# A change to a kernel

A Trainium2 kernel in raw Bass. Each change is traced through the code before it is run; then its result is given, and at the end why.

## The inputs

From the reference program:

~~~python
D_MODEL = 1024
BATCH = 1
SEQ = 256
DEPTH = 1
HEAD_DIM = 64
N_HEADS_MOBA = 8
N_HEADS_SB = 8
D_MOBA = N_HEADS_MOBA * HEAD_DIM
D_SB = N_HEADS_SB * HEAD_DIM
MOBA_BLOCK = 256
MOBA_TOP_K = 3
Q_CHUNK = 128
ROPE_THETA = 500000.0
ROPE_DIM = HEAD_DIM // 4
D_FF = 2816
FFN_RES = 0.5
EPS = 1e-6
D_IN = 3 * D_MOBA + 3 * D_SB + 2 * D_MODEL
NEG = -1e30
DEPTH_2 = 2
CHUNK = 64
N_MEM = 256
A_GROUPS = 4
A_GROUP_DIM = 128
A_WIDTH = A_GROUPS * A_GROUP_DIM
A_BLOCK = 128
FOX_HEADS = 8
FOX_HEAD_DIM = 64
FOX_WIDTH = FOX_HEADS * FOX_HEAD_DIM
Q_BLOCK = 128
POOL_WINDOWS = (2, 4, 8, 16)
POOL_GROUP_DIM = 128
POOL_WIDTH = len(POOL_WINDOWS) * POOL_GROUP_DIM
CONV_WIDTH = 512
CONV_K = 3
MIX_WIDTH = 1024
EVEN_IN = 2 * A_WIDTH + 3 * FOX_WIDTH + FOX_HEADS
ODD_IN = POOL_WIDTH + 3 * CONV_WIDTH
XA_HEADS = 4
XA_HEAD_DIM = 128
XA_WIDTH = XA_HEADS * XA_HEAD_DIM
D_FF_2 = -(-(8 * D_MODEL) // (3 * 256)) * 256
N_EVEN = (DEPTH_2 + 1) // 2
N_ODD = DEPTH_2 // 2
def setup_inputs(seed=0):
    out = dict(first_inputs(seed))
    for name, value in second_inputs(seed + 1).items():
        if name != "x":
            out[name + "_2"] = value
    return out
def setup_inputs(seed=0):
    import zlib
    import numpy as np
    out = dict(_drawn_inputs(seed))
    spreads = {}
    factors = {'b_gate': 8.0,
     'g_xa_2': 8.0,
     'g_mem_2': 5.558,
     'xa_gq_2': 8.0,
     'xa_gk_2': 8.0,
     'e_g_qn_2': 5.912,
     'e_g_kn_2': 5.207,
     'o_s_pool_2': 2.95}
    for name, (base, spread) in spreads.items():
        noise = np.random.default_rng([zlib.crc32(name.encode()), seed]).standard_normal(out[name].shape)
        drawn = base * np.exp(spread * noise) if base else spread * noise
        out[name] = __import__('jax').numpy.asarray(drawn.astype(out[name].dtype))
    for name, factor in factors.items():
        out[name] = (out[name] * factor).astype(out[name].dtype)
    return out
~~~

## The kernel

This version passes the check below. Parts that the changes do not touch are left out, as marked.

~~~python
from contextlib import ExitStack
import numpy as np
import concourse.bass as bass
from concourse import mybir
from concourse.alu_op_type import AluOpType as ALU
F32 = mybir.dt.float32
F32R = mybir.dt.float32r
I32 = mybir.dt.int32
U16 = mybir.dt.uint16
ACT = mybir.ActivationFunctionType
AX = mybir.AxisListType
P = 128
T = 256
NT = T // P
D = 1024
KT = D // P
FF = 2816
FC = 256
NFC = FF // FC
NEG = -1e30
EPS = 1e-6
ROPE_HALF = 8
POOL_WINDOWS = (2, 4, 8, 16)
UNIT = 1024
# ... lines 25 to 30 stand in the diff
          ("xq0", 4), ("xo0", 4), ("ffn2", 66), ("o_in", 16), ("o_out", 8), ("xq1", 4), ("xo1", 4), ("ffn3", 66)]
FIRST = {}
TOTAL = 0
for _name, _count in STREAM:
    FIRST[_name] = TOTAL
    TOTAL += _count
NFFN = 2 * NRAW
# ... lines 38 to 66 left out
def shape_constants():
    idx = np.arange(P)
    ident = np.eye(P, dtype=np.float32)
# ... lines 70 to 95 left out
def two_block_kernel(nc, d, out):
    ctx = ExitStack()
    with ctx:
        def sb(name, shape, dt=F32):
            return ctx.enter_context(nc.sbuf_tensor("sb_" + name, shape, dt))
        def sem(name):
            return ctx.enter_context(nc.semaphore(name))
        raw = sb("raw", [P, NRAW, UNIT])
        wh = sb("wh", [P, NSPLIT, UNIT], F32R)
        wl = sb("wl", [P, NSPLIT, UNIT], F32R)
        x = sb("x", [P, NT, D])
        aTh = sb("aTh", [P, KT, T], F32R)
        aTl = sb("aTl", [P, KT, T], F32R)
# ... lines 109 to 123 left out
        ident = sb("ident", [P, P])
        tri = sb("tri", [P, P])
        ones = sb("ones", [P, 384])
# ... lines 127 to 135 left out
        ssq = sb("ssq", [P, 24])
# ... lines 137 to 159 left out
        gf = gates[:, :, :].rearrange("p t c -> p (t c)")
        final_gain = zf[:, 0:D]
        gvB = z[:, 1, 5, :]
        raws = [raw[:, i, :] for i in range(NRAW)]
        for t, m in ((0, 2), (0, 4), (1, 2)):
            raws.append(z[:, t, m:m + 2, :].rearrange("p m c -> p (m c)"))
        mem_x = gf[:, 0:NT * D].rearrange("p (t c) -> p t c", t=NT)
        kTm = [gf[:, D * l:D * l + D].rearrange("p (h t) -> p h t", h=4) for l in range(2)]
        memT = gf[:, NT * D:].rearrange("p (k t) -> p k t", k=KT)
# ... lines 169 to 175 stand in the diff
        planesT = probs[:, 3, :].bitcast(U16)
        hT = probsT[:, 0, :].rearrange("p (k t) -> p k t", k=2)
        hT_halves = probsT[:, 0, :].bitcast(U16).rearrange("p (k t r h) -> p h k t r", k=2, t=NT, h=2)
        soft = shared[:, 0:768].rearrange("p (s c) -> p s c", s=2)
# ... lines 180 to 191 left out
        bank = [ctx.enter_context(nc.psum_tensor(f"bank{i}", [P, 512], F32)) for i in range(8)]
        def kview(ap):
            return ap.rearrange("(k p) n -> p k n", p=P)
        ffn_w = [tuple(kview(d[n][l]) for n in names) for names, l in (
# ... lines 196 to 201 left out
        FFN_FIRST_BANK = [2, 4, 2, 2]
# ... lines 203 to 206 left out
        MEM1_FILL = 4
        AFTER_OUT = (2, 4, 5, 7, 8)
        loaded = [sem(f"loaded{i}") for i in range(NFFN)]
# ... lines 210 to 221 stand in the diff
        first_low = sem("first_low")
        x_ready = sem("x_ready")
        x_pre = sem("x_pre")
        xt_psum = sem("xt_psum")
        a_high = sem("a_high")
        a_low = sem("a_low")
        ssq_done = sem("ssq_done")
# ... lines 229 to 255 left out
        ident_in = sem("ident_in")
# ... lines 257 to 344 left out
        xv = d["x"][0].rearrange("(t p) c -> p t c", p=P)
        block = ctx.enter_context(nc.Block())
        @block.sync
        def _(sp):
# ... lines 349 to 352 left out
            def free_raw(u, c=0):
                if not isinstance(c, int):
                    sp.wait_ge(low_done, u - NFFN + 1 + 6 * c)
                    return
                u += 6 * c
                if BEFORE[u] is not None:
                    sp.wait_ge(low_done, BEFORE[u] + 1)
                if u in Z_FREE:
                    sp.wait_ge(units_used, Z_FREE[u])
            def load_square(u, w, k0, n0):
                free_raw(u)
                for j in range(2):
                    sp.dma_start(raws[SLOT[u]][:, 512 * j:512 * j + 512],
                                 w[:, k0 + j, n0:n0 + 512]).then_inc(loaded[SLOT[u]], 16)
# ... lines 367 to 369 left out
            def load_quarters(u, w):
                for i, (kq, h) in enumerate(QUARTERS):
                    free_raw(u + i)
                    for j in range(2):
                        dst = raws[SLOT[u + i]][:, 512 * j:512 * j + 512].rearrange("p (k n) -> p k n", k=2)
                        k0 = 4 * kq + 2 * j
                        sp.dma_start(dst, w[:, k0:k0 + 2, 256 * h:256 * h + 256]).then_inc(loaded[SLOT[u + i]], 16)
            def load_gate_up(u, f, i, chunk, c=0):
                free_raw(u, c)
                dst = raws[SLOT[u]].rearrange("p (k g n) -> p g k n", k=2, g=2)
                for g in range(2):
                    sp.dma_start(dst[:, g], ffn_w[f][g][:, 2 * i:2 * i + 2, bass.ds(FC * chunk, FC)])\
                      .then_inc(loaded[SLOT[u]], 16)
            def load_down(u, f, k, c=0):
                free_raw(u, c)
                for j in range(2):
                    sp.dma_start(raws[SLOT[u]][:, 512 * j:512 * j + 512],
                                 ffn_w[f][2][:, bass.ds(k, 1), 512 * j:512 * j + 512])\
# ... lines 388 to 422 stand in the diff
            for m, n0 in enumerate(W_IN_COLS):
                load_chunk(FIRST["w_in"] + 4 * m, w_in, n0)
            for n in range(2):
# ... lines 426 to 437 left out
            for m, n0 in enumerate(E_IN_COLS):
                load_chunk(FIRST["e_in"] + 4 * m, e_in, n0)
# ... lines 440 to 457 left out
            for n in range(2):
                for t in range(NT):
                    sp.wait_ge(x_ready, 32 + 2 * n + t + 1)
                    sp.dma_start(ov[:, t, 512 * n:512 * n + 512], x[:, t, 512 * n:512 * n + 512])\
                      .then_inc(stored, 16)
            sp.wait_ge(stored, 64)
        @block.gpsimd
        def _(pool):
            links = [0]
            def link(ins):
                links[0] += 1
                ins.then_inc(pool_chain, 1)
                pool.wait_ge(pool_chain, links[0])
            pool.memset(zeros[:].bitcast(F32), 0.0).then_inc(const_set, 1)
            pool.memset(half_neg[:], -0.5).then_inc(const_set, 1)
            pool.memset(wf_hl_flat[:, 16 * KT:].bitcast(F32), 0.0).then_inc(const_set, 1)
            pool.memset(ones[:], 1.0).then_inc(const_set, 1)
            pool.wait_ge(const_set, 4)
            def token_rstd(stat, n):
                pool.wait_ge(ssq_done, 2 * (n + 1))
                c = slice(2 * stat, 2 * stat + 2)
                link(pool.tensor_scalar(msq[:, c], ssq[:, c], 1.0 / D, EPS, ALU.mult, ALU.add))
                pool.tensor_tensor(rstd[:, c], msq[:, c], half_neg[:, 0:2], ALU.pow).then_inc(rstd_ready, 1)
            def head_rstd(n, slot, count, width, scaled=False):
                pool.wait_ge(hssq_done, n + 1)
                a, b = (1.0, width * EPS) if scaled else (1.0 / width, EPS)
# ... lines 484 to 494 stand in the diff
                           allow_slow_non_contiguous=True).then_inc(pos_in, 16)
            fr = d["c_inv_freq"]
            pool.dma_start(invf[:], bass.AP(fr.tensor, fr.offset, [[0, P], [1, ROPE_HALF]])).then_inc(pos_in, 16)
# ... lines 498 to 500 left out
            link(pool.tensor_copy(pos_f[:], pos_i[:]))
            for t in range(NT):
                ins = pool.tensor_scalar(ang[:, t, :], invf[:], pos_f[:, t:t + 1], None, ALU.mult)
            link(ins)
            MAGIC = 1.5 * 2.0 ** 23
            for _ in range(2):
                link(pool.tensor_scalar(turn[:], ang[:], float(1.0 / (2.0 * np.pi)), MAGIC, ALU.mult, ALU.add))
                link(pool.tensor_scalar(turn[:], turn[:], MAGIC, None, ALU.subtract))
                link(pool.tensor_copy(turn_h[:], turn[:]))
                link(pool.tensor_tensor(turn_l[:], turn[:], turn_h[:].bitcast(F32), ALU.subtract))
# ... lines 511 to 517 left out
            for i in range(4):
                pool.wait_ge(units_used, 30 + 6 * i)
                pool.dma_start(gates[:, 0, 512 * i:512 * i + 512], bass.AP(bg.tensor, bg.offset + 512 * i, [[0, P], [1, 512]]))\
                    .then_inc(bias_in, 16)
            pool.wait_ge(units_used, 54)
            pool.dma_start(tri[:], d["c_tri"]).then_inc(consts_in, 16)
            pool.dma_start(causal[:], d["c_causal"]).then_inc(consts_in, 16)
            pool.wait_ge(units_used, 60)
# ... lines 526 to 528 left out
            pool.tensor_scalar(turn_p[:], turn_p[:], -1.0, float(np.pi / 2), ALU.mult, ALU.add).then_inc(cos_arg, 1)
# ... lines 530 to 537 left out
            for i in range(4):
                pool.wait_ge(units_used, FIRST["ffn1"] + 9 + 6 * i)
                pool.dma_start(memT[:, 2 * i:2 * i + 2, :], d["h_memT"][:, 2 * i:2 * i + 2, :]).then_inc(memt_in, 16)
                pool.wait_ge(units_used, FIRST["ffn1"] + 12 + 6 * i)
                pool.dma_start(mem_x[:, :, 256 * i:256 * i + 256], mv[:, :, 256 * i:256 * i + 256]).then_inc(mem_in, 16)
            for i in range(2):
                pool.wait_ge(units_used, FIRST["ffn1"] + 36 + 6 * i)
                pool.dma_start(final_gain[:, 512 * i:512 * i + 512], bass.AP(fn.tensor, fn.offset + 512 * i, [[0, P], [1, 512]]))\
                    .then_inc(fin_in, 16)
            pool.wait_ge(units_used, FIRST["ffn1"] + 48)
# ... lines 548 to 571 left out
        def _(act):
            links = [0]
            def link(ins):
                links[0] += 1
                ins.then_inc(act_chain, 1)
                act.wait_ge(act_chain, links[0])
            def copy(dst, src, scale=1.0):
                return act.activation(dst, src, ACT.Copy, scale=scale)
            def split(u, c=0):
                u = u + LEAD
                if isinstance(c, int):
                    u, c = u + 6 * c, 0
                    if u >= TOTAL:
                        return
                act.wait_ge(loaded[SLOT[u]], 32 * NTH[u] + 32 * c)
                if u >= NSPLIT:
                    act.wait_ge(units_used, u - NSPLIT + 1 + 6 * c)
                copy(wh[:, u % NSPLIT, :], raws[SLOT[u]]).then_inc(high_done, 1)
            def splits(u, n):
                for i in range(n):
                    split(u + i)
            def xt_high_pair(norm, g):
                col = NORM_FILL[norm][1]
                act.wait_ge(xt_psum, 4 * (norm - 1) + g + 1)
                for j in range(2):
                    copy(aTh[:, 2 * g + j, :], bank[6 + g % 2][:, T * j:T * j + T],
                         vecs[:, col + 2 * g + j:col + 2 * g + j + 1]).then_inc(a_high, 1)
# ... lines 599 to 605 stand in the diff
            def token_ssq(stat, src):
                for t in range(NT):
                    junk_free()
                    squares[0] += 1
                    act.activation(junk[:], src[:, t, :], ACT.Square,
                                   accum_out=ssq[:, 2 * stat + t:2 * stat + t + 1]).then_inc(ssq_done, 1)
# ... lines 612 to 617 left out
            def ffn(f, tail=None):
# ... lines 619 to 623 left out
                def ht_step(n, dst):
                    act.wait_ge(ht_psum, 2 * f + n)
                    copy(dst, bank[6][:, :]).then_inc(ht_high, 1)
# ... lines 627 to 631 left out
                def turned_step(c):
                    act.wait_ge(hT_joined, (NFC - 2) * f + c)
                    copy(hTh[:, :, :], hT).then_inc(ht_high, 1)
                def turn_hidden():
                    act.dma_start_transpose(planesT.rearrange("p (b r) -> p b r", r=P), planes).then_inc(planes_turned, 16)
                def body(c, turned, tail_chunk=False):
# ... lines 638 to 642 left out
                    act.wait_ge(units_used, u + 8 + 6 * c)
# ... lines 644 to 655 left out
                        splits(u - 2, 2)
                    xt_high(norm, 1)
                split(u)
                if f > 0:
# ... lines 660 to 669 stand in the diff
                    body(c, True)
                body(NFC - 2, True, True)
                ht_step(2, aTh[:, 6:8, :])
# ... lines 673 to 704 stand in the diff
            xt_high(1, 1)
            split(u0)
            token_ssq(1, x)
# ... lines 708 to 714 left out
            def qt_evac(at, k, scale):
                act.wait_ge(at.qt_psum, 2 * k + 1)
                copy(qkT[:, k, 0:2, :], bank[QT_BANKS[k]][:, :], scale).then_inc(at.qt_evac_a, 1)
            def mix_high(m):
                act.wait_ge(units_used, u0 + 4 * m + 4)
                copy(z[:, 0, m, :], bank[W_IN_BANKS[m]][:, :], rs(1, 0)).then_inc(mix_evac_a, 1)
# ... lines 721 to 743 left out
            def pt_step(at, i, width, src=bank[6]):
# ... lines 745 to 747 left out
                copy(probsT[:, i % 2, 0:width], src[:, 0:width]).then_inc(at.pt_evac, 1)
            def y_step(at, i, kt0):
# ... lines 750 to 753 left out
                copy(yTh[:, kt0 + j, :], bank[7][:, T * (j % 2):T * (j % 2) + T]).then_inc(at.y_high, 1)
# ... lines 755 to 800 left out
            def merged_high(half):
                for g in (2 * half, 2 * half + 1):
                    act.wait_ge(mgt_psum, g + 1)
                    copy(yTh[:, 2 * g:2 * g + 2, :], bank[MERGED_BANKS[g]][:, :]).then_inc(mgt_high, 1)
# ... lines 805 to 808 left out
            def memory_high():
                act.wait_ge(memt_in, 64)
                for k in range(KT):
                    col = COL["g_mem_2"] + k
                    copy(yTh[:, k, :], memT[:, k, :], vecs[:, col:col + 1]).then_inc(m0_high, 1)
# ... lines 814 to 819 left out
            def evac(n_units, bank_, stat, dst, done, func=ACT.Copy, tiles=(0,)):
                act.wait_ge(units_used, n_units)
# ... lines 822 to 825 left out
            def head_squares(src, done, dst=junk[:]):
# ... lines 827 to 832 left out
                act.activation(dst.rearrange("p (t c) -> p t c", t=NT), src, ACT.Square).then_inc(sq_done, 1)
# ... lines 834 to 841 left out
            copy(wf_hl[:, :, 0:8], wf[:, :, :]).then_inc(wf_high, 1)
# ... lines 843 to 886 left out
            def memory_high_1(i):
                act.wait_ge(units_used, u0 + 17 + i)
                for k in (2 * i, 2 * i + 1):
                    col = COL["g_mem_2"] + KT + k
                    copy(aTh[:, k, :], memT[:, k, :], vecs[:, col:col + 1]).then_inc(a_high, 1)
# ... lines 892 to 897 left out
            for g in range(2):
                act.wait_ge(ya_psum, g + 1)
                copy(yTh[:, 2 * g:2 * g + 2, :], bank[6 + g][:, :]).then_inc(ya_high, 1)
# ... lines 901 to 911 left out
            def cross(l):
# ... lines 913 to 919 left out
                for h in range(2):
                    act.wait_ge(units_used, u + 3 + h)
                    c = slice(256 * h, 256 * h + 256)
                    copy(z[:, 0, 0, c], bank[4 - 4 * h][:, 0:256], rs(norm, 0)).then_inc(even_evac_a, 1)
# ... lines 924 to 927 left out
                for i in range(7):
# ... lines 929 to 940 left out
                    if 3 <= i:
                        act.wait_ge(at.pv_psum, 4 * l + i - 2)
                        copy(yTh[:, i - 3, :], bank[XA_Y_BANKS[(i - 3) % 2]][:, 0:T]).then_inc(at.y_high, 1)
# ... lines 944 to 956 left out
            copy(poolT[:, 0:2, :], bank[4][:, :]).then_inc(pool_evac[0], 1)
# ... lines 958 to 967 left out
            copy(xgT[:, 0:2, 2:258], bank[4][:, :]).then_inc(xgt_evac[0], 1)
# ... lines 969 to 971 left out
            for g in range(2):
                act.wait_ge(yd_ready, g + 1)
                copy(yTh[:, 4 + 2 * g:6 + 2 * g, :], convT[:, 2 * g:2 * g + 2, :]).then_inc(yd_high, 1)
# ... lines 975 to 978 left out
        def _(dve):
            links = [0]
            def link(ins):
                links[0] += 1
                ins.then_inc(dve_chain, 1)
                dve.wait_ge(dve_chain, links[0])
            def rs(stat, t):
                return rstd[:, 2 * stat + t:2 * stat + t + 1]
            def split(u, c=0):
                u = u + LEAD
                if isinstance(c, int):
                    u, c = u + 6 * c, 0
                    if u >= TOTAL:
                        return
                dve.wait_ge(high_done, u + 1 + 6 * c)
                dve.tensor_tensor(wl[:, u % NSPLIT, :], raws[SLOT[u]],
                                  wh[:, u % NSPLIT, :].bitcast(F32), ALU.subtract).then_inc(low_done, 1)
            def splits(u, n):
                for i in range(n):
                    split(u + i)
            def xt_low_pair(norm, g):
                fill, col = NORM_FILL[norm]
                dve.wait_ge(a_high, 8 * fill + 2 * g + 2)
                for j in range(2):
                    k = 2 * g + j
                    dve.scalar_tensor_tensor(aTl[:, k, :], bank[6 + g % 2][:, T * j:T * j + T],
                                             vecs[:, col + k:col + k + 1], aTh[:, k, :].bitcast(F32),
                                             ALU.mult, ALU.subtract).then_inc(a_low, 1)
# ... lines 1007 to 1037 left out
            def ffn(f, done, norm_after, tail=None):
# ... lines 1039 to 1044 left out
                def ht_step(c, low, high):
                    dve.wait_ge(ht_high, NFC * f + c + 1)
                    dve.tensor_tensor(low, bank[6][:, :], high.bitcast(F32), ALU.subtract).then_inc(ht_low, 1)
# ... lines 1048 to 1053 left out
                def turned_step(c):
                    dve.wait_ge(ht_high, NFC * f + c + 1)
                    dve.tensor_tensor(hTl[:, :, :], hT, hTh[:, :, :].bitcast(F32), ALU.subtract).then_inc(ht_low, 1)
                def body(c, turned):
# ... lines 1058 to 1062 left out
                    for i in range(2, 4):
                        split(u + 4 + i, c)
                    mul_step(c + 1)
                    for i in range(2):
# ... lines 1067 to 1075 stand in the diff
                    body(c, True)
                body(NFC - 2, True)
                ht_step(NFC - 1, aTl[:, 6:8, :], aTh[:, 6:8, :])
                if tail is not None:
                    tail()
                split(u + 64)
                hand_over(ffn_alpha[f], [2, 4], [(acc_done, 3 * f + 1), (acc_done, 3 * f + 2), (acc_done, 3 * f + 3),
                                                 (units_used, u + 66)], done, norm_after, [u + 65])
            def first_xt_low(k):
# ... lines 1085 to 1107 stand in the diff
                link(dve.tensor_scalar(vecs[0:64, col:col + 1], vecs[0:64, col:col + 1], 0.125, None, ALU.mult))
                dve.wait_ge(x_in, 32)
            ffn(0, x_ready, 1, before_hand_over)
            u0 = FIRST["w_in"]
            dve.wait_ge(rstd_ready, RSTD_ORDER[1] + 1)
            dve.wait_ge(consts_in, 48)
            def evac(n_units, bank_, stat, dst, done):
                dve.wait_ge(units_used, n_units)
# ... lines 1116 to 1142 left out
            def scores_step(at, heads, i):
# ... lines 1144 to 1146 left out
                if i >= 2:
                    before = heads[i - 2][0]
# ... lines 1149 to 1161 left out
            def weights_step(at, heads, i):
                kind, _ = heads[i]
                n_sb = sum(k == "sb" for k, _ in heads)
                if kind == "sb":
# ... lines 1166 to 1172 left out
                    dve.tensor_tensor(s, s, csum[:, :], ALU.subtract).then_inc(at.arg_done, 1)
# ... lines 1174 to 1179 left out
            def y_step(at, i, kt0):
# ... lines 1181 to 1184 left out
                dve.tensor_tensor(yTl[:, kt0 + j, :], bank[7][:, T * (j % 2):T * (j % 2) + T],
                                  yTh[:, kt0 + j, :].bitcast(F32), ALU.subtract).then_inc(at.y_low, 1)
# ... lines 1187 to 1194 left out
            def gate_b_step(n):
                c = slice(D + 512 * n, D + 512 * n + 512)
                dve.wait_ge(units_used, FIRST["branch_sb"] + 2 * n + 2)
# ... lines 1198 to 1210 left out
            def gate_step(m):
                c = slice(512 * (m - 6), 512 * (m - 6) + 512)
                dve.wait_ge(units_used, u0 + 4 * m + 4)
                for t in reversed(range(NT)):
                    dve.scalar_tensor_tensor(gates[:, t, c], bank[W_IN_BANKS[m] + t][:, :], rs(1, t), gates[:, 0, c],
                                             ALU.mult, ALU.add).then_inc(gate_evac, 1)
# ... lines 1217 to 1245 left out
            def merge(n):
                a, b = slice(512 * n, 512 * n + 512), slice(D + 512 * n, D + 512 * n + 512)
                dve.wait_ge(units_used, FIRST["branch_moba"] + 2 + 2 * n)
                for t in range(NT):
                    link(dve.tensor_tensor(gates[:, t, a], gates[:, t, a], bank[4 - 4 * n + t][:, :], ALU.mult))
                    dve.tensor_tensor(gates[:, t, a], gates[:, t, a], gates[:, t, b], ALU.add).then_inc(mg_ready, 1)
            def merged_low(half):
                for g in (2 * half, 2 * half + 1):
                    dve.wait_ge(mgt_high, g + 1)
                    dve.tensor_tensor(yTl[:, 2 * g:2 * g + 2, :], bank[MERGED_BANKS[g]][:, :],
                                      yTh[:, 2 * g:2 * g + 2, :].bitcast(F32), ALU.subtract).then_inc(mgt_low, 1)
# ... lines 1257 to 1265 left out
            def memory_low():
                for k in range(KT):
                    dve.wait_ge(m0_high, k + 1)
                    col = COL["g_mem_2"] + k
                    dve.scalar_tensor_tensor(yTl[:, k, :], memT[:, k, :], vecs[:, col:col + 1],
                                             yTh[:, k, :].bitcast(F32), ALU.mult, ALU.subtract).then_inc(m0_low, 1)
# ... lines 1272 to 1283 left out
            def head_sums(n, slot, heads, src=junk[:]):
                dve.wait_ge(sq_done, n + 1)
                dve.tensor_reduce(hssq[:, slot, 0:NT * heads], src.rearrange("p (h c) -> p h c", h=NT * heads),
                                  AX.X, ALU.add).then_inc(hssq_done, 1)
# ... lines 1288 to 1303 left out
            dve.tensor_tensor(wf_hl[:, :, 8:16], wf[:, :, :], wf_hl[:, :, 0:8].bitcast(F32), ALU.subtract).then_inc(wf_low, 1)
# ... lines 1305 to 1332 left out
            dve.scalar_tensor_tensor(logf[:, :, :], logf[:, :, :], 0.0, logt[:, :, :], ALU.min, ALU.subtract).then_inc(f_ready, 1)
# ... lines 1334 to 1362 left out
            def memory_low_1(i):
                for k in (2 * i, 2 * i + 1):
                    col = COL["g_mem_2"] + KT + k
                    dve.wait_ge(a_high, 8 * MEM1_FILL + k + 1)
                    dve.scalar_tensor_tensor(aTl[:, k, :], memT[:, k, :], vecs[:, col:col + 1],
                                             aTh[:, k, :].bitcast(F32), ALU.mult, ALU.subtract).then_inc(a_low, 1)
# ... lines 1369 to 1385 left out
            for g in range(2):
                dve.wait_ge(ya_high, g + 1)
                dve.tensor_tensor(yTl[:, 2 * g:2 * g + 2, :], bank[6 + g][:, :], yTh[:, 2 * g:2 * g + 2, :].bitcast(F32),
                                  ALU.subtract).then_inc(ya_low, 1)
# ... lines 1390 to 1405 left out
            def cross(l):
# ... lines 1407 to 1409 left out
                def q_pair(h):
                    dve.wait_ge(units_used, u + 3 + h)
# ... lines 1412 to 1418 left out
                for i in range(7):
# ... lines 1420 to 1439 left out
                    for j in {4: (0, 1), 5: (2,), 6: (3,)}.get(i, ()):
                        dve.wait_ge(at.y_high, 4 * l + j + 1)
                        dve.tensor_tensor(yTl[:, j, :], bank[XA_Y_BANKS[j % 2]][:, 0:T], yTh[:, j, :].bitcast(F32),
                                          ALU.subtract).then_inc(at.y_low, 1)
# ... lines 1444 to 1457 left out
            for g in range(4):
                dve.wait_ge(yc_high, 2 * (g // 2) + 2)
                dve.scalar_tensor_tensor(yTl[:, g, :], bank[6 + g // 2][:, T * (g % 2):T * (g % 2) + T],
                                         vecs[:, COL["o_s_pool_2"] + g:COL["o_s_pool_2"] + g + 1],
                                         yTh[:, g, :].bitcast(F32), ALU.mult, ALU.subtract).then_inc(yc_low, 1)
# ... lines 1463 to 1488 left out
            for g in range(2):
                dve.wait_ge(yd_high, g + 1)
                dve.tensor_tensor(yTl[:, 4 + 2 * g:6 + 2 * g, :], convT[:, 2 * g:2 * g + 2, :],
                                  yTh[:, 4 + 2 * g:6 + 2 * g, :].bitcast(F32), ALU.subtract).then_inc(yd_low, 1)
# ... lines 1493 to 1497 left out
        def _(pe):
            def tok(t):
                return slice(P * t, P * t + P)
# ... lines 1501 to 1504 left out
            def square(u, k0, lh, ll, banks, start, stop, c=0, halfway=None):
                pe.wait_ge(low_done, u + 1 + 6 * c)
                order = [(j, t) for j in range(2) for t in range(NT)]
                for j, t in order:
                    if (j, t) == (1, 0) and halfway is not None:
                        halfway()
                    w = slice(512 * j, 512 * j + 512)
# ... lines 1512 to 1530 stand in the diff
                    if before is not None and i in before:
                        before[i]()
                    second = None
                    if ready is not None:
                        sem_, n = ready
                        if i == 0:
                            pe.wait_ge(sem_, n + 1)
                            second = lambda: pe.wait_ge(sem_, n + 2)
                        else:
                            pe.wait_ge(sem_, n + 2 * i + 2)
                    square(u + i, 2 * i, lh, ll, banks, i == 0, i == 3, halfway=second)
            def transposes(dst, tiles):
                for j in range(2):
                    for t in range(NT):
                        ins = pe.transpose(dst[:, T * j + P * t:T * j + P * t + P], tiles(j, t), ident[:])
                return ins
            def a_ready(norm):
                return a_low, 8 * NORM_FILL[norm][0]
            def xt_half(norm, half):
                fill = NORM_FILL[norm][0]
                for g in (2 * half, 2 * half + 1):
                    if norm in AFTER_OUT and half == 0:
                        pe.wait_ge(x_ready, 4 * (norm - 1) + g + 1)
                    elif g % 2 == 0:
                        pe.wait_ge(x_ready, 4 * (norm - 1) + 2 * half + 2)
# ... lines 1556 to 1568 stand in the diff
                def transpose_hidden(c):
                    for t in range(NT):
                        pe.wait_ge(h_ready, 2 * NFC * f + t + 1 + 2 * c)
                        for j in range(2):
                            ins = pe.transpose(bank[6][:, T * j + P * t:T * j + P * t + P], hid[:, t, tok(j)], ident[:])
                    ins.then_inc(ht_psum, 1)
                def down(u_slot, k, n, t, start, stop, high, low):
# ... lines 1576 to 1585 stand in the diff
                    for n in range(2):
                        for t in range(NT):
# ... lines 1588 to 1600 stand in the diff
                with pe.Fori(1, NFC - 2, 1) as c:
                    pe.wait_ge(h_ready, 2 * NFC * f + 2 + 2 * c)
                    gate_up(c)
# ... lines 1604 to 1608 left out
                gate_up(c)
# ... lines 1610 to 1614 left out
                pe.wait_ge(low_done, u + 66)
                for n in range(2):
                    for t in range(NT):
                        if n == 1 and t == 1 and norm_after is not None:
                            xt_half(norm_after, 0)
                        for k in range(2):
                            ins = down(u + 64 + k, k, n, t, False, k == 1, aTh[:, 6:8, :], aTl[:, 6:8, :])
                            if n == 1 and t == 1:
                                ins.then_inc(units_used, 1)
# ... lines 1624 to 1637 left out
            def qt(at, k, m, ready):
# ... lines 1639 to 1642 left out
                for g in range(2):
                    transposes(bank[QT_BANKS[k] + g], lambda j, t: z[:, t, m, tok(2 * g + j)]).then_inc(at.qt_psum, 1)
# ... lines 1645 to 1766 left out
            def km_transposes(l, n_normed):
                pe.wait_ge(heads_normed, n_normed)
                for g in range(2):
                    transposes(bank[6 + g], lambda j, t: kz[l][:, t, tok(2 * g + j)]).then_inc(km_psum, 1)
# ... lines 1771 to 1830 left out
            for i in range(12):
                if i == 0:
# ... lines 1833 to 1837 left out
                    for g in range(2):
                        transposes(bank[6 + g], lambda j, t: z[:, t, 2, tok(2 * g + j)]).then_inc(ya_psum, 1)
# ... lines 1840 to 1988 left out
    return {"h_xT": k_tiles(inputs["x"][0].T), "h_memT": k_tiles(inputs["mem_2"][0].T),
            "h_vecs": np.concatenate(vecs, axis=1), "h_wsT": inputs["e_w_s_2"][0].transpose(2, 0, 1)}
# ... lines 1991 to 2005 left out
~~~

## The check

Each version is built for the chip and then run in the instruction-level simulator with its race detector on. The run must end, and the outputs must be finite and agree with the reference within bounds. A version can fail by a data race, a semaphore race, a deadlock, NaN or inf, wrong values, a read of memory that it has not written, or a refusal by the build. The simulator fills memory that was never written with NaN and refuses most reads of bytes that still belong to an earlier tile.

## Change 1, to the kernel above

~~~diff
--- before.py
+++ after.py
@@ -25,6 +25,7 @@
 NRAW = 3
 NSPLIT = 6
 WARM_UP = 8
+FRONT = [(0, 0), (1, 0), (0, 1), (0, 2), (0, 3), (1, 1), (1, 2), (1, 3)]
 LEAD = 4
 STREAM = [("ffn0", 66), ("w_in", 40), ("branch_sb", 4), ("branch_moba", 4), ("w_out", 8),
           ("ffn1", 66), ("mem_k0", 4), ("mem_v0", 4), ("e_in", 20), ("mem_k1", 4), ("mem_v1", 4), ("e_out", 8),
@@ -169,7 +170,6 @@
         band = gf[:, NT * D:NT * D + 4 * 384].rearrange("p (g t) -> p g t", g=4)
         wpool = gf[:, NT * D + 4 * 384:].rearrange("p (g d) -> p g d", g=4)
         xT = gf[:, 0:KT * T].rearrange("p (k t) -> p k t", k=KT)
-        xsq = gf[:, KT * T:2 * KT * T]
         hid = scores[:, :, 0:FC]
         hid_halves = scores[:, :, :].bitcast(U16).rearrange("p t (c h) -> p h t c", h=2)[:, :, :, 0:FC]
         planes = probs[:, 2, :].bitcast(U16)
@@ -210,12 +210,9 @@
         high_done = sem("high_done")
         low_done = sem("low_done")
         units_used = sem("units_used")
-        xt_in = [sem(f"xt_in{i}") for i in range(3)]
+        xt_in = [sem(f"xt_in{i}") for i in range(5)]
         x_in = sem("x_in")
         vecs_in = sem("vecs_in")
-        xsq_done = sem("xsq_done")
-        xsq_added = sem("xsq_added")
-        xsq_psum = sem("xsq_psum")
         memt_in = sem("memt_in")
         first_loaded = sem("first_loaded")
         first_high = sem("first_high")
@@ -388,35 +385,43 @@
                       .then_inc(loaded[SLOT[u]], 16)
             def load_ffn(f):
                 u = FIRST[f"ffn{f}"]
-                for i in range(4):
-                    if f == 0 and i == 0:
-                        load_first_unit()
-                    else:
-                        load_gate_up(u + i, f, i, 0)
-                    if f == 0 and i == 0:
-                        sp.dma_start(xT[:, 2:4, :], d["h_xT"][:, 2:4, :]).then_inc(xt_in[1], 16)
-                    if f == 0 and i == 1:
-                        sp.dma_start(xT[:, 4:KT, :], d["h_xT"][:, 4:KT, :]).then_inc(xt_in[2], 16)
-                if f == 0:
-                    sp.dma_start(ident[:], d["c_ident"]).then_inc(ident_in, 16)
                 def load_pass(c):
                     for i in range(4):
                         load_gate_up(u + 4 + i, f, i, c + 1, c)
                     for k in range(2):
                         load_down(u + 8 + k, f, 2 * c + k, c)
-                load_pass(0)
                 if f == 0:
-                    for t in range(NT):
-                        sp.dma_start(x[:, t, :], xv[:, t, :]).then_inc(x_in, 16)
+                    load_front()
+                else:
+                    for i in range(4):
+                        load_gate_up(u + i, f, i, 0)
+                    load_pass(0)
                 with sp.Fori(1, NFC - 1, 1) as c:
                     load_pass(c)
                 for k in range(2):
                     load_down(u + 64 + k, f, 2 * (NFC - 1) + k)
-            def load_first_unit():
+            def load_xt(n, a, b):
+                sp.dma_start(xT[:, a:b, :], d["h_xT"][:, a:b, :]).then_inc(xt_in[n], 16)
+            def load_front():
+                for u in range(2):
+                    load_early_unit(u, FRONT[u][0])
+                for u in range(2, 5):
+                    load_xt(u, 2 * u - 2, 2 * u)
+                    load_gate_up(u, 0, FRONT[u][1], FRONT[u][0])
+                load_gate_up(5, 0, FRONT[5][1], FRONT[5][0])
+                sp.dma_start(ident[:], d["c_ident"]).then_inc(ident_in, 16)
+                for t in range(NT):
+                    sp.dma_start(x[:, t, :], xv[:, t, :]).then_inc(x_in, 16)
+                for u in range(6, 8):
+                    load_gate_up(u, 0, FRONT[u][1], FRONT[u][0])
+                for k in range(2):
+                    load_down(8 + k, 0, k)
+            def load_early_unit(u, chunk):
+                n0 = FC * chunk
                 for k in range(2):
                     for g in range(2):
-                        sp.dma_start(raw[:, 0, 512 * k + FC * g:512 * k + FC * g + FC], ffn_w[0][g][:, k, 0:FC])\
-                          .then_inc(first_loaded if k == 0 else loaded[0], 16)
+                        sp.dma_start(raws[u][:, 512 * k + FC * g:512 * k + FC * g + FC], ffn_w[0][g][:, k, n0:n0 + FC])\
+                          .then_inc(first_loaded if k == 0 else loaded[u], 16)
             load_ffn(0)
             w_in, w_sb, w_mo = kview(d["w_in"][0]), kview(d["w_branch_sb"][0]), kview(d["w_branch_moba"][0])
             w_o = kview(d["w_out"][0])
@@ -484,11 +489,6 @@
                 link(pool.tensor_scalar(hmsq[:, slot, 0:count], hssq[:, slot, 0:count], a, b, ALU.mult, ALU.add))
                 pool.tensor_tensor(hr[:, slot, 0:count], hmsq[:, slot, 0:count], half_neg[:, 0:count], ALU.pow)\
                     .then_inc(hr_ready, 1)
-            for h in range(2):
-                a = h * KT * T // 2
-                pool.wait_ge(xsq_done, h + 1)
-                link(pool.tensor_tensor(xsq[:, a:a + 2 * T], xsq[:, a:a + 2 * T], xsq[:, a + 2 * T:a + 4 * T], ALU.add))
-                pool.tensor_tensor(xsq[:, a:a + T], xsq[:, a:a + T], xsq[:, a + T:a + 2 * T], ALU.add).then_inc(xsq_added, 1)
             token_rstd(0, 0)
             pool.wait_ge(units_used, 12)
             pool.dma_start(pos_i[:], d["positions"].rearrange("b (t p) -> p (b t)", p=P),
@@ -599,7 +599,7 @@
             def xt_high(norm, half):
                 for g in (2 * half, 2 * half + 1):
                     xt_high_pair(norm, g)
-            squares = [NT]
+            squares = [0]
             def junk_free():
                 if squares[0]:
                     act.wait_ge(ssq_done, squares[0])
@@ -660,10 +660,16 @@
                     token_ssq(norm, x)
                     load_tables(SILU_SET)
                 split(u + 1)
+                if f == 0:
+                    split(u + 2)
+                    act.wait_ge(x_in, 32)
+                    token_ssq(norm, x)
                 rstd_known(norm)
-                act.wait_ge(units_used, u + 4)
+                act.wait_ge(units_used, u + 4 if f > 0 else u + 5)
                 silu_step(0, FFN_FIRST_BANK[f])
-                splits(u + 2, 2)
+                if f > 0:
+                    split(u + 2)
+                split(u + 3)
                 ht_step(1, hTh[:, :, :])
                 body(0, False)
                 with act.Fori(1, NFC - 2, 1) as c:
@@ -673,32 +679,32 @@
                 if tail is not None:
                     tail()
                 splits(u + 64, 2)
-            act.dma_start(xT[:, 0:2, :], d["h_xT"][:, 0:2, :]).then_inc(xt_in[0], 16)
             act.dma_start(vecs[:], d["h_vecs"]).then_inc(vecs_in, 16)
+            for k in range(2):
+                act.dma_start(xT[:, k, :], d["h_xT"][:, k, :]).then_inc(xt_in[k], 16)
             load_tables(SILU_SET)
-            def first_xt_high(a, b):
+            def first_xt_high(n, a, b):
+                act.wait_ge(xt_in[n], 16)
                 for k in range(a, b):
                     copy(aTh[:, k, :], xT[:, k, :], vecs[:, k:k + 1]).then_inc(a_high, 1)
-            def first_squares(h):
-                a = h * KT * T // 2
-                act.activation(xsq[:, a:a + 4 * T], gf[:, a:a + 4 * T], ACT.Square).then_inc(xsq_done, 1)
+            def early_split(u, k):
+                c = slice(512 * k, 512 * k + 512)
+                if k == 0:
+                    act.wait_ge(first_loaded, 32 * u + 32)
+                else:
+                    act.wait_ge(loaded[u], 32)
+                copy(wh[:, u, c], raws[u][:, c]).then_inc(first_high if k == 0 else high_done, 1)
             act.wait_ge(vecs_in, 16)
-            act.wait_ge(xt_in[0], 16)
-            first_xt_high(0, 1)
-            act.wait_ge(first_loaded, 32)
-            copy(wh[:, 0, 0:512], raw[:, 0, 0:512]).then_inc(first_high, 1)
-            first_xt_high(1, 2)
-            act.wait_ge(loaded[0], 32)
-            copy(wh[:, 0, 512:UNIT], raw[:, 0, 512:UNIT]).then_inc(high_done, 1)
-            act.wait_ge(xt_in[1], 16)
-            first_xt_high(2, 4)
-            split(1 - LEAD)
-            act.wait_ge(xt_in[2], 16)
-            first_xt_high(4, KT)
+            for k in range(2):
+                first_xt_high(k, k, k + 1)
+                early_split(0, k)
+            for k in range(2):
+                early_split(1, k)
+            first_xt_high(2, 2, 4)
             split(2 - LEAD)
-            first_squares(0)
+            first_xt_high(3, 4, 6)
             split(3 - LEAD)
-            first_squares(1)
+            first_xt_high(4, 6, KT)
             ffn(0)
             u0 = FIRST["w_in"]
             xt_high(1, 0)
@@ -1067,9 +1073,11 @@
                         split(u + 8 + i, c)
                 splits(u, 2)
                 if f == 0:
-                    first_sums()
+                    split(u + 2)
                 mul_step(0, FFN_FIRST_BANK[f])
-                splits(u + 2, 2)
+                if f > 0:
+                    split(u + 2)
+                split(u + 3)
                 ht_step(0, hTl[:, :, :], hTh[:, :, :])
                 body(0, False)
                 with dve.Fori(1, NFC - 2, 1) as c:
@@ -1085,23 +1093,24 @@
                 dve.wait_ge(a_high, k + 1)
                 dve.scalar_tensor_tensor(aTl[:, k, :], xT[:, k, :], vecs[:, k:k + 1], aTh[:, k, :].bitcast(F32),
                                          ALU.mult, ALU.subtract).then_inc(a_low, 1)
-            first_xt_low(0)
-            dve.wait_ge(first_high, 1)
-            dve.tensor_tensor(wl[:, 0, 0:512], raw[:, 0, 0:512], wh[:, 0, 0:512].bitcast(F32), ALU.subtract)\
-               .then_inc(first_low, 1)
-            first_xt_low(1)
-            dve.wait_ge(high_done, 1)
-            dve.tensor_tensor(wl[:, 0, 512:UNIT], raw[:, 0, 512:UNIT], wh[:, 0, 512:UNIT].bitcast(F32), ALU.subtract)\
-               .then_inc(low_done, 1)
+            def early_split(u, k):
+                c = slice(512 * k, 512 * k + 512)
+                dve.wait_ge(first_high if k == 0 else high_done, u + 1)
+                dve.tensor_tensor(wl[:, u, c], raws[u][:, c], wh[:, u, c].bitcast(F32), ALU.subtract)\
+                   .then_inc(first_low if k == 0 else low_done, 1)
+            for k in range(2):
+                first_xt_low(k)
+                early_split(0, k)
+            for k in range(2):
+                early_split(1, k)
             first_xt_low(2)
             first_xt_low(3)
-            split(1 - LEAD)
-            for k in range(4, KT):
-                first_xt_low(k)
-            splits(2 - LEAD, 2)
-            def first_sums():
-                dve.wait_ge(xsq_psum, 1)
-                dve.tensor_copy(ssq[:, 0:NT], bank[7][:, 0:16:8]).then_inc(ssq_done, NT)
+            split(2 - LEAD)
+            first_xt_low(4)
+            first_xt_low(5)
+            split(3 - LEAD)
+            first_xt_low(6)
+            first_xt_low(7)
             def before_hand_over():
                 dve.wait_ge(vecs_in, 16)
                 col = COL["e_g_qn_2"]
@@ -1512,19 +1521,19 @@
                     ins = products(bank[banks + t][:, :], lh[:, k0 + j, tok(t)], ll[:, k0 + j, tok(t)],
                                    wh[:, u % NSPLIT, w], wl[:, u % NSPLIT, w], start and j == 0, stop and j == 1)
                 ins.then_inc(units_used, 1)
-            def first_unit():
+            def early_unit(u, banks):
                 for k in range(2):
-                    pe.wait_ge(first_high if k == 0 else high_done, 1)
+                    pe.wait_ge(first_high if k == 0 else high_done, u + 1)
                     pe.wait_ge(a_high, k + 1)
                     w = slice(512 * k, 512 * k + 512)
                     for t in range(NT):
-                        pe.matmul(bank[FFN_FIRST_BANK[0] + t][:, :], aTh[:, k, tok(t)], wh[:, 0, w], start=k == 0, stop=False)
+                        pe.matmul(bank[banks + t][:, :], aTh[:, k, tok(t)], wh[:, u, w], start=k == 0, stop=False)
                     pe.wait_ge(a_low, k + 1)
                     for t in range(NT):
-                        pe.matmul(bank[FFN_FIRST_BANK[0] + t][:, :], aTl[:, k, tok(t)], wh[:, 0, w], start=False, stop=False)
-                    pe.wait_ge(first_low if k == 0 else low_done, 1)
+                        pe.matmul(bank[banks + t][:, :], aTl[:, k, tok(t)], wh[:, u, w], start=False, stop=False)
+                    pe.wait_ge(first_low if k == 0 else low_done, u + 1)
                     for t in range(NT):
-                        ins = pe.matmul(bank[FFN_FIRST_BANK[0] + t][:, :], aTh[:, k, tok(t)], wl[:, 0, w], start=False, stop=False)
+                        ins = pe.matmul(bank[banks + t][:, :], aTh[:, k, tok(t)], wl[:, u, w], start=False, stop=False)
                 ins.then_inc(units_used, 1)
             def chunk(u, banks, ready=None, lh=aTh, ll=aTl, before=None, begun=0):
                 for i in range(begun, 4):
@@ -1556,13 +1565,6 @@
                     if g >= 2:
                         pe.wait_ge(a_low, 8 * fill + 2 * g - 2)
                     transposes(bank[6 + g % 2], lambda j, t: x[:, t, tok(2 * g + j)]).then_inc(xt_psum, 1)
-            def sum_squares():
-                pe.wait_ge(xsq_added, 2)
-                for t in range(NT):
-                    for h in range(2):
-                        a = h * KT * T // 2 + P * t
-                        ins = pe.matmul(bank[7][:, 8 * t:8 * t + 8], xsq[:, a:a + P], ones[:, 0:8], start=h == 0, stop=h == 1)
-                ins.then_inc(xsq_psum, 1)
             def ffn(f, norm_after):
                 u, norm = FIRST[f"ffn{f}"], FFN_NORM[f]
                 acc = [[bank[2 + 2 * n + t] for n in range(2)] for t in range(NT)]
@@ -1576,10 +1578,10 @@
                     w = slice(512 * n, 512 * n + 512)
                     return products(acc[t][n][:, :], high[:, k, tok(t)], low[:, k, tok(t)],
                                     wh[:, u_slot % NSPLIT, w], wl[:, u_slot % NSPLIT, w], start, stop)
-                def gate_up(c, halfway=None):
-                    for i in range(4):
-                        if i == 2 and halfway is not None:
-                            halfway()
+                def gate_up(c, before=None, at=2, begun=0):
+                    for i in range(begun, 4):
+                        if i == at and before is not None:
+                            before()
                         square(u + 4 + i, 2 * i, aTh, aTl, 0, i == 0, i == 3, c)
                 def down_unit(c, k, start=False):
                     pe.wait_ge(low_done, u + 9 + k + 6 * c)
@@ -1588,13 +1590,14 @@
                             ins = down(u + 8 + k, k, n, t, start, False, hTh, hTl)
                     ins.then_inc(units_used, 1)
                 if f == 0:
-                    first_unit()
-                    chunk(u, FFN_FIRST_BANK[f], a_ready(norm), begun=1)
-                    sum_squares()
+                    early_unit(0, FFN_FIRST_BANK[f])
+                    early_unit(1, 0)
+                    chunk(u + 1, FFN_FIRST_BANK[f], a_ready(norm), begun=1)
                     pe.wait_ge(ident_in, 16)
+                    gate_up(0, lambda: transpose_hidden(0), 3, 1)
                 else:
                     chunk(u, FFN_FIRST_BANK[f], a_ready(norm), before={1: lambda: xt_half(norm, 1)})
-                gate_up(0, lambda: transpose_hidden(0))
+                    gate_up(0, lambda: transpose_hidden(0))
                 pe.wait_ge(ht_low, NFC * f + 1)
                 down_unit(0, 0, True)
                 down_unit(0, 1)
~~~

### Trace

**Step 1. The hunks in order.**
- `FRONT` gives (chunk, k-pair) for units 0 to 7.
- `xsq` and its three semaphores go; `xt_in` grows from 3 to 5.
- `load_ffn(0)` becomes `load_front`, with `load_xt` and `load_early_unit`. The latter fills `raws[0]` and `raws[1]` and increments `first_loaded` and `loaded[u]`.
- Pool loses the `xsq` additions.
- ACT: `squares` starts at 0; in ffn 0 it splits unit 6 early, waits `x_in` 32, runs `token_ssq`, and waits `units_used` 5. `early_split` reads `first_loaded`, and `xT` tiles 0 and 1 are loaded from ACT.
- DVE: matching `early_split`, reordered low parts, no `first_sums`.
- PE: `early_unit(u, banks)`, no `sum_squares`, `gate_up` with `before`, `at`, `begun`.

**Step 2. Does each unit hold what PE multiplies?** `FRONT` gives unit 0 = chunk 0 pair 0, unit 1 = chunk 1 pair 0, units 2, 3, 4 = chunk 0 pairs 1, 2, 3, units 5, 6, 7 = chunk 1 pairs 1, 2, 3. PE runs `early_unit(0, 2)`, `early_unit(1, 0)`, then `chunk(u + 1, ..., begun=1)`. The latter calls `square(u + 1 + i, 2 * i)` for i = 1, 2, 3: units 2, 3, 4 with k0 2, 4, 6. `gate_up(0, ..., 3, 1)` calls `square(u + 4 + i, 2 * i)`: units 5, 6, 7. Banks 2 and 3 start in unit 0 at k = 0, banks 0 and 1 in unit 1 at k = 0; the rest has `start` false. The sums are complete, and no other group opens in those banks between.

**Step 3. Split order against PE counts.** ACT's `high_done` increments go unit 0, 1, 2, 3, then 4, 5, 6, 7. DVE follows with `low_done` in the same order: `early_split(0,1)` gives 1, `early_split(1,1)` gives 2, `split(2 - LEAD)` gives 3, `split(3 - LEAD)` gives 4. PE waits `low_done` u+1, so 3, 4, 5 for units 2, 3, 4. `first_high` and `first_low` each reach 1 and 2, incremented by one engine for both units. ACT and DVE queues are strict FIFO by the Trainium skill's tensor engine page, so 1 means unit 0 there. The activation waits for i = 1, 2, 3 are `a_low` 4, 6, 8, and DVE issues those low parts in index order.

**Step 4. Ring reuse.** Unit 6 lands in `wh` slot 0 after `units_used` 1, unit 7 in slot 1 after `units_used` 2. PE uses slots 0 and 1 in `early_unit(0)` and `early_unit(1)`, whose last matmuls increment. SP's `free_raw(6)` concerns the raw slot of unit 0; the `BEFORE` table is left out, but the `low_done` counts keep their old meaning. No overwrite shows.

**Step 5. Can the front deadlock?** `token_ssq(norm, x)` sits on ACT behind `x_in` 32. SP issues both x loads before units 6 and 7, and nothing ahead of them waits for a later ACT step. ACT's `split(u + 2)` for unit 6 comes before that wait and needs unit 6 loaded, which needs only `low_done` 1. PE needs `low_done` 5 for unit 4, and DVE reaches it before `mul_step`. Then `units_used` 5 releases `silu_step`. PE's squares 5 and 6 need `low_done` 6 and 7, given by `splits(u, 2)` and `split(u + 2)` ahead of `mul_step`. `transpose_hidden(0)` before unit 7 waits for the product; unit 7's split follows `mul_step` and needs nothing from that transpose. No cycle.

**Step 6. The statistics.** Formerly DVE raised `ssq_done` by `NT`; now `token_ssq` raises it by one for each of two tiles, and `squares = [0]` fits. Pool's `token_rstd(0, 0)` waits for 2 and reads `ssq[:, 0:2]`, which ACT now writes through `accum_out`. Tile 0 skips the junk wait because nothing has written `junk` yet, and tile 1 waits `ssq_done` 1. The waits on `xsq_done`, `xsq_added` and `xsq_psum` left with their increments. `ones` keeps its memset.

**Step 7. The `xT` loads.** Five semaphores, one DMA each: ACT issues tiles 0 and 1 to `xt_in[0]` and `xt_in[1]`, SP issues pairs to 2, 3 and 4. Each `first_xt_high` waits 16 on its own semaphore. No count is shared there.

**Step 8. Does `first_loaded >= 32` mean that unit 0 has landed?** For k = 0, `load_early_unit` does `.then_inc(first_loaded if k == 0 else loaded[u], 16)` for g = 0 and g = 1. For u = 0 this adds 32; for u = 1 it adds another 32 to the same semaphore. SP issues in sequence:
- unit 0, k 0: two DMAs, `first_loaded` +32
- unit 0, k 1: two DMAs, `loaded[0]` +32
- unit 1, k 0: two DMAs, `first_loaded` +32

No `wait_ge` stands in `load_early_unit`, nor in `load_front` between the two calls, so all four k = 0 DMAs can be in flight together. ACT's `early_split(0, 0)` waits `first_loaded, 32 * u + 32` = 32 and then reads `raws[0][:, 0:512]`.

Issue order on SP does not close this. The Trainium skill's DMA page says that completion is not FIFO per issuing engine. It warns that two DMAs in flight on one semaphore can meet an earlier wait with the later one's increments, and asks for a semaphore per in-flight slot. Here 16 from unit 0's g = 0 and 16 from unit 1's g = 0 make 32 while unit 0's g = 1 columns are still arriving. The old code had one unit on `first_loaded`, total 32, so 32 meant everything.

**Step 9. Does another wait order it?** Unit 1's DMAs would have to be issued after ACT passes its wait. SP waits for nothing from ACT there, and `loaded[0]` is awaited only after the k = 0 copy. The wait for unit 1, 64, is the full total and is sound. `loaded[0]` and `loaded[1]` carry 32 each before the next reuse. `x_in` is awaited only at its full 32. The fault is confined to the wait for 32.

**Step 10. Weighing.** Steps 2 to 7 close for sums, rings, statistics and progress. Step 8 stays open on the printed lines: a partial-count wait on a semaphore with four unordered DMA increments. It is met at the first weight split, and the same gap lets the copy of `raws[0]` run against its DMA. In a simulation whose DMAs land in issue order, values would come out right, so only the race check objects. The wait itself, which different increments can meet, comes ahead of the data race that follows from it. The forecast is a semaphore race on `first_loaded`, with some doubt left in case the detector takes same-queue DMAs as ordered.

Verdict before the run: it fails with a semaphore race (chance of passing: 21 in 100).

### Result

The version failed with a semaphore race.

~~~text
SemaphoreRace: Activation (I-1179) waits for semaphore $117 first_loaded >= 32, which can be met by SP (I-52) (incremented it to 16), SP (I-53) (incremented it to 32) and also by SP (I-56) (incremented it to 48), SP (I-57) (incremented it to 64): on hardware the wait may pass after either.
~~~

## Trying a fix

Step 8 found this. SP I-52 and I-53 raise `first_loaded` to 16 and 32 for unit 0; I-56 and I-57 raise it to 48 and 64 for unit 1. The Activation wait for 32, I-1179, needs a semaphore that only unit 0's pair can fill.

~~~diff
--- before.py
+++ after.py
@@ -215,5 +215,5 @@
         vecs_in = sem("vecs_in")
         memt_in = sem("memt_in")
-        first_loaded = sem("first_loaded")
+        first_loaded = [sem(f"first_loaded{i}") for i in range(2)]
         first_high = sem("first_high")
         first_low = sem("first_low")
@@ -422,5 +422,5 @@
                     for g in range(2):
                         sp.dma_start(raws[u][:, 512 * k + FC * g:512 * k + FC * g + FC], ffn_w[0][g][:, k, n0:n0 + FC])\
-                          .then_inc(first_loaded if k == 0 else loaded[u], 16)
+                          .then_inc(first_loaded[u] if k == 0 else loaded[u], 16)
             load_ffn(0)
             w_in, w_sb, w_mo = kview(d["w_in"][0]), kview(d["w_branch_sb"][0]), kview(d["w_branch_moba"][0])
@@ -691,5 +691,5 @@
                 c = slice(512 * k, 512 * k + 512)
                 if k == 0:
-                    act.wait_ge(first_loaded, 32 * u + 32)
+                    act.wait_ge(first_loaded[u], 32)
                 else:
                     act.wait_ge(loaded[u], 32)
~~~

Each early unit now has its own semaphore with exactly two increments of 16, so 32 is the full total and no other DMA can meet the wait. The change dropped three semaphores and added two, so one more only restores the earlier number. Order and data are untouched. The remaining risk is a second fault in the new front that this race hid, perhaps against a left-out line; the printed counts show none. Chance of passing: 87 in 100.

The patched version passed the check.

The run confirms that one semaphore for each early unit clears the race and that no second fault lay behind it in the check; the patched version was not run on a chip. The patch cures the fault: each wait for 32 is now for a full total, with no order added between the loads. It gives up no overlap, and one semaphore more is its whole cost. The text before the patch says that the wait "needs" such a semaphore, which is too strict: SP could instead wait for `first_loaded` 32 before it issues the `k == 0` loads of unit 1, at the price of their overlap with those of unit 0. No other printed place needs the same mend.

## Why change 1 failed

A wait for at least a count of DMA increments is safe only if each increment that it did not count is ordered after the wait, or after the increments that it counted. Neither holds between the two early units. The earlier kernel put only one unit on this semaphore, two DMAs and a wait for their full total.

A chip could be harmed (not run): the DMA page of the Trainium skill reports stale reads on trn2 from a semaphore shared by DMAs in flight, and here `copy(wh[:, u, c], raws[u][:, c])` could read columns of unit 0 that have not landed.

The trace in hindsight. The forecast was right, and by the true cause. Step 8 decided it, and the message confirms its count. Step 9 rightly leaves the wait for unit 1 as sound, since it asks for the full total. Its sentence that unit 1's DMAs "would have to be issued after ACT passes its wait" is too strict: increments ordered after unit 0's two would also be safe. SP waits for neither, so the finding stands.

One step says more than the printed lines show. Step 5 says "nothing ahead of them waits for a later ACT step"; `load_gate_up` for units 2 to 5 calls `free_raw`, whose `BEFORE` and `Z_FREE` tables are in left-out lines, so that sentence was a guess there. So was "which needs only `low_done` 1" for unit 6, which rests on the same tables and which the run does not show. The first one held: the patched version issues the same loads in the same order and ran to the end. Step 4 names the same gap openly.

The result settles the doubt in step 10 over same-queue DMAs: the checker does not take these as ordered.

To carry over. When a change puts a second group of DMAs on a semaphore that had one, check every wait below the new total: unless the later DMAs' increments are ordered after that wait, or after the increments that it counts, they can meet it.
